# A change to a kernel

A Trainium2 kernel in Tile for eight cores. Each change is traced through the code before it is run; then its result is given, and at the end why.

## The inputs

From the reference program:

~~~python
D_MODEL = 1024
BATCH = 1
SEQ = 512
DEPTH = 2
CHUNK = 64
D_MIX = D_MODEL
GM_WIDTH = D_MIX // 2
GM_HEADS = 8
GM_HEAD_DIM = GM_WIDTH // GM_HEADS
GM_BLOCK = 128
SB_WIDTH = D_MIX - GM_WIDTH
SB_HEADS = 8
SB_HEAD_DIM = SB_WIDTH // SB_HEADS
SB_BLOCK = 128
IN_COLS = 2 * GM_WIDTH + 3 * SB_WIDTH
PEER_HEADS = 8
PEER_QUERY_DIM = 256
PEER_HALF = PEER_QUERY_DIM // 2
N_KEYS = 128
N_EXPERTS = N_KEYS * N_KEYS
PEER_TOPK = 16
PEER_BLOCK = 128
ADA_SCALE = 0.5
EPS = 1e-6
kernel_name = "hybrid_gmlp_stickbreaking_peer_adaln"
_drawn_inputs = setup_float32
def setup_float32(seed: int = 0) -> dict:
    key = jax.random.key(0)
    ks = jax.random.split(key, 20)
    f32 = jnp.float32
    nrm = lambda k, shape, s: jax.random.normal(k, shape, f32) * s
    L, D = DEPTH, D_MODEL
    return {
        "x": nrm(ks[0], (BATCH, SEQ, D), 1.0),
        "c": nrm(ks[1], (BATCH, D), 1.0),
        "ada_w": nrm(ks[2], (L, D, 6 * D), ADA_SCALE * D ** -0.5),
        "ada_b": nrm(ks[3], (L, 6 * D), 0.02),
        "norm_mix": 1.0 + nrm(ks[4], (L, D), 0.05),
        "norm_ffn": 1.0 + nrm(ks[5], (L, D), 0.05),
        "w_in": nrm(ks[6], (L, D, IN_COLS), D ** -0.5),
        "gm_ws": nrm(ks[7], (L, GM_HEADS, GM_BLOCK, GM_BLOCK), GM_BLOCK ** -0.5),
        "gm_bs": 1.0 + nrm(ks[8], (L, GM_HEADS, GM_BLOCK), 0.1),
        "gm_vnorm": 1.0 + nrm(ks[9], (L, GM_WIDTH), 0.05),
        "out_norm_a": 1.0 + nrm(ks[10], (L, GM_WIDTH), 0.05),
        "out_norm_b": 1.0 + nrm(ks[11], (L, SB_WIDTH), 0.05),
        "w_out": nrm(ks[12], (L, D_MIX, D), D_MIX ** -0.5),
        "peer_wq": nrm(ks[13], (L, D, PEER_HEADS * PEER_QUERY_DIM), D ** -0.5),
        "peer_k1": nrm(ks[14], (L, N_KEYS, PEER_HALF), PEER_HALF ** -0.5),
        "peer_k2": nrm(ks[15], (L, N_KEYS, PEER_HALF), PEER_HALF ** -0.5),
        "peer_u": nrm(ks[16], (L, N_EXPERTS, D), D ** -0.5),
        "peer_v": nrm(ks[17], (L, N_EXPERTS, D), PEER_HEADS ** -0.5),
        "final_norm": 1.0 + nrm(ks[18], (D,), 0.05),
    }
def setup_float32(seed=0):
    import zlib
    import numpy as np
    out = dict(_drawn_inputs(seed))
    spreads = {}
    factors = {'norm_ffn': 2.988, 'gm_vnorm': 4.664, 'out_norm_a': 3.31, 'out_norm_b': 3.27}
    for name, (base, spread) in spreads.items():
        noise = np.random.default_rng([zlib.crc32(name.encode()), seed]).standard_normal(out[name].shape)
        drawn = base * np.exp(spread * noise) if base else spread * noise
        out[name] = __import__('jax').numpy.asarray(drawn.astype(out[name].dtype))
    for name, factor in factors.items():
        out[name] = (out[name] * factor).astype(out[name].dtype)
    return out
def setup_inputs():
    return {k: jnp.asarray(v).astype(jnp.bfloat16) for k, v in setup_float32(0).items()}
~~~

## The kernel

This version passes the check below. Parts that the changes do not touch are left out, as marked.

~~~python
import heapq
import itertools
import concourse.bass as bass
from concourse import mybir
f32, bf, i32, u16 = mybir.dt.float32, mybir.dt.bfloat16, mybir.dt.int32, mybir.dt.uint16
AF = mybir.ActivationFunctionType
ALU = mybir.AluOpType
AX = mybir.AxisListType
W8 = ("core_a", "core_b", "hbm")
EPS = 1e-6
GROUPS = [list(range(8))]
L, D, NT = 2, 1024, 4
SKEW = 4.0
UX = 10
D0, D1, D2 = 3, 2, 1
PU0 = 15
PU1 = 15
HW = ("op", {"G": 1.11})
NACT, NEF, NEM, NGR = 3, 3, 2, 2
AHEAD = 3
RAW = 1
VWAIT = 11
NUN = 4
ADAEFF = 1.2
WARM = 65
UFIRST = True
D3 = 3
VW = 4
CP = ((0, 10, 20, 30), (40, 50, 60, 70))
VP = ((0, 10, 20, 30), (40, 50, 60, 70))
UP = ((0, 10, 20, 30), (40, 50, 60, 70))
def input_shard_spec():
    return {
        "gm_ws": (None, W8, None, None),
        "gm_bs": (None, W8, None),
        "gm_vnorm": (None, W8),
        "peer_wq": (None, None, W8),
        "peer_u": (None, W8, None),
        "peer_v": (None, W8, None),
    }
class Plan:
    LAT = 0.16
    def __init__(self, res):
        self.now, self.seq = 0.0, itertools.count()
        self.time, self.free_at, self.ready = [], {}, []
        self.res, self.blocked, self.events, self.waiters = dict(res), {}, set(), {}
    def spawn(self, gen, prio, at=None, pending=None):
        heapq.heappush(self.time, (self.now if at is None else at, next(self.seq), gen, prio, pending))
    def set(self, ev):
        self.events.add(ev)
        for gen, prio in self.waiters.pop(ev, []):
            self.spawn(gen, prio)
    def step(self, gen, prio, pending):
        while True:
            try:
                cmd, arg = pending or next(gen)
            except StopIteration:
                return
            pending = None
            if cmd == "op":
                self.ready.append((prio, next(self.seq), arg, gen))
                return
            if cmd == "wait":
                self.spawn(gen, prio, self.now + arg)
                return
            if cmd == "prio":
                prio = arg
            elif cmd == "get":
                if self.res[arg] > 0:
                    self.res[arg] -= 1
                else:
                    heapq.heappush(self.blocked.setdefault(arg, []), (prio, next(self.seq), gen))
                    return
            elif cmd == "put":
                if self.blocked.get(arg):
                    p, _, g = heapq.heappop(self.blocked[arg])
                    self.spawn(g, p)
                else:
                    self.res[arg] += 1
            elif cmd == "ev" and arg not in self.events:
                self.waiters.setdefault(arg, []).append((gen, prio))
                return
    def run(self):
        while self.time or self.ready:
            granted = True
            while granted:
                granted = False
                self.ready.sort(key=lambda r: r[:2])
                for n, (prio, _, opts, gen) in enumerate(self.ready):
                    free = [(c, e) for e, c in opts.items() if self.free_at.get(e, 0.0) <= self.now + 1e-9]
                    if free:
                        cost, eng = min(free, key=lambda f: (f[1] != "A", f))
                        del self.ready[n]
                        self.free_at[eng] = self.now + cost
                        heapq.heappush(self.time, (self.now + cost, next(self.seq), None, prio, None))
                        self.grant(gen, prio, eng, cost)
                        granted = True
                        break
            if not self.time:
                assert not self.ready
                break
            t, _, gen, prio, pending = heapq.heappop(self.time)
            self.now = max(self.now, t)
            if gen is not None:
                self.step(gen, prio, pending)
        assert not self.waiters and not any(self.blocked.values()), (self.waiters, self.blocked)
    def grant(self, gen, prio, eng, cost):
        try:
            nxt = gen.send(eng)
        except StopIteration:
            return
        self.spawn(gen, prio, self.now + cost + self.LAT, nxt)
def V(c):
    return "op", {"V": c}
def A(c):
    return "op", {"A": c}
def P(c):
    return "op", {"P": c}
def G(c):
    return "op", {"G": c}
def X(v, a):
    return "op", {"V": v, "A": a}
def VG(v, g):
    return "op", {"V": v, "G": g}
def GET(t):
    return "get", t
def PUT(t):
    return "put", t
def WAIT(d):
    return "wait", d
def EV(e):
    return "ev", e
def kernel(tc, ins, outs):
# ... lines 134 to 136 left out
    pid = sync.partition_id()
    plan = Plan({"pm": 4, "pu": 2, "pv": 2, "un": NUN, "ef": NEF, "em": NEM, "act": NACT, "gr": NGR, "DMA": 1,
                 "en": 1, "stick": 1, "mix": 2, "topk": 1, "gs": 1, "norm": 3, "pb": 2, "om": 1, "prm": 2})
    def cprio(l, j):
        return CP[l][j]
    with tc.sbuf_pool(name="const", bufs=1) as cp, \
# ... lines 143 to 145 left out
        def psum(shape, dt, tag, name):
            return pp.tile(shape, dt, tag=tag, bufs={"pu": 2, "pv": 2, "pm": 4}[tag], name=name)
        def pm(shape, dt=f32, name="pm"):
            return psum(shape, dt, "pm", name)
        warm = cp.tile([128, 1], f32, name="warm")
        vec.memset(warm[:], 0.0)
        act.activation(warm[:], warm[:], AF.Gelu_apprx_tanh)
        vrow = cp.tile([128, 128], bf, name="vrow")
# ... lines 154 to 156 left out
        def late_vectors():
            sync.dma_start(out=vrow2[0:16, :], in_=ins["norm_ffn"].rearrange("l (k p) -> (l k) p", p=128))
            sync.dma_start(out=vrow2[16:18, 0:64], in_=ins["out_norm_a"].rearrange("l (r c) -> r l c", c=64)[bass.ds(pid, 1), :, :])
            sync.dma_start(out=vrow2[16:18, 64:128], in_=ins["out_norm_b"].rearrange("l (r c) -> r l c", c=64)[bass.ds(pid, 1), :, :])
            sync.dma_start(out=vrow2[18:20, :], in_=ins["gm_bs"].rearrange("l h p -> (l h) p"))
            sync.dma_start(out=vrow2[20:28, :], in_=ins["final_norm"].rearrange("(k p) -> k p", p=128))
        vrow2 = cp.tile([64, 128], bf, name="vrow2")
        vec.memset(vrow2[:], 0.0)
        xin = wk.tile([128, 1024], bf, tag="un", bufs=NUN, name="xin")[0:64, 0:D]
        xsrc = ins["x"][0].rearrange("(j c i) d -> c j i d", j=4, c=8)
        def load_x():
            sync.dma_start(out=xin, in_=xsrc[bass.ds(pid, 1), :, :, :])
            sync.dma_start(out=vrow[8:20, :], in_=ins["ada_b"].rearrange("l (i r p) -> r (l i) p", r=8, p=128)[bass.ds(pid, 1), :, :])
        onesf = cp.tile([128, 128], f32, name="onesf")
        vec.memset(onesf[:], 1.0)
        identf = cp.tile([128, 128], f32, name="identf")
        pool_e.affine_select(out=identf[:], in_=onesf[:], pattern=[[-1, 128]], compare_op=ALU.is_equal,
                             fill=0.0, base=0, channel_multiplier=1)
        ident = cp.tile([128, 128], bf, name="ident")
        vec.tensor_copy(ident[:], identf[:])
        ones = cp.tile([128, 128], bf, name="ones")
        vec.memset(ones[:], 1.0)
        iota = cp.tile([128, 128], bf, name="iota")
        pool_e.iota(iota[:], pattern=[[1, 128]], base=0, channel_multiplier=0, allow_small_or_imprecise_dtypes=True)
        iota4 = cp.tile([128, 128, 4], bf, name="iota4")
        vec.tensor_copy(iota4[:], iota[:].unsqueeze(2).to_broadcast([128, 128, 4]))
        zer = cp.tile([128, 128], f32, name="zer")
        vec.memset(zer[:], 0.0)
        masknf = wk.tile([128, 128], f32, tag="h1", bufs=3, name="masknf")
        pool_e.affine_select(out=masknf[:], in_=zer[:], pattern=[[-1, 128]], compare_op=ALU.is_gt,
                             fill=-1e30, base=0, channel_multiplier=1)
        mhalf = cp.tile([128, 2], f32, name="mhalf")
        vec.memset(mhalf[:], -0.5)
        maskn = cp.tile([128, 128], bf, name="maskn")
        vec.tensor_copy(maskn[:], masknf[:])
        self32 = cp.tile([128, 16], f32, name="self32")
        vec.tensor_reduce(out=self32[:], in_=identf[:].rearrange("p (r i) -> p i r", i=16), axis=AX.X, op=ALU.add)
        sel = cp.tile([128, 16], bf, name="sel")
        vec.tensor_copy(sel[:], self32[:])
        issued = []
        def load(parts, depth, eff=1.0):
            yield GET("DMA")
            for nbytes, emit in parts:
                ins_ = emit()
                if ins_ is not None:
                    issued.append(ins_.ins)
                    if len(issued) > depth:
                        tc.add_manual_dep(issued[-1], issued[-1 - depth].name,
                                          mybir.DependencyInfo(mybir.DependencyClass.Sync, mybir.DependencyReason.DATA),
                                          reason="short DMA queues")
                dt = nbytes / 330e3 * eff
                yield WAIT(max(dt + 0.05, (dt + 2.0) / depth))
            yield PUT("DMA")
        adaw, w_in, w_out, wq, kT, wsT, vg = ({} for _ in range(7))
        uT, vt = {}, {}
        def load_ada(l, depth, parts):
            src = ins["ada_w"][l].rearrange("(k p) (i r c) -> r i p k c", p=128, i=6, r=8)
            for t in parts:
                a = wp.tile([128, 2, 8, 128], bf, tag=f"vt{4 * l + t}", bufs=1, name=f"adaw{l}_{t}")
                adaw[l, t] = a
                yield from load([(128 * 2048, lambda z=z: sync.dma_start(
                    out=a[:, z, :, :], in_=src[bass.ds(pid, 1), 2 * t + z, :, :, :])) for z in range(2)], depth, ADAEFF)
            if parts[0] == 0:
                plan.spawn(modulation(l, 0, 2), (0 if l == 0 else 500), plan.now + 2.0)
            if parts[-1] == 2:
                plan.spawn(modulation(l, 2, 6), (5 if l == 0 else 500), plan.now + 2.0)
        def load_in(l, depth):
            w = wp.tile([128, 8, 320], bf, tag="w_in", bufs=1, name=f"w_in{l}")
            src = ins["w_in"][l].rearrange("(k p) (g h c) -> g p k h c", p=128, g=5, h=8)
            for slot, g in enumerate((0, 1, 4, 2, 3)):
                if l == 0 and slot == 2:
                    yield EV(("sent", 0, 0))
                    yield WAIT(0.3)
                yield from load([(128 * 8 * 128, lambda: sync.dma_start(
                    out=w[:, :, slot * 64:slot * 64 + 64], in_=src[g, :, :, bass.ds(pid, 1), :]))], depth, 1.8)
            w_in[l] = w
            def small():
                vg[l] = wp.tile([128, 64], bf, tag="vg", bufs=2, name=f"vg{l}")
                sync.dma_start(out=vg[l][:], in_=ins["gm_vnorm"][l:l + 1, :].to_broadcast([128, 64]))
                wsr = wk.tile([128, 128], bf, tag="wsr", bufs=2, name=f"wsr{l}")
                sync.dma_start(out=wsr[:], in_=ins["gm_ws"][l, 0])
                plan.spawn(ws_transpose(l, wsr), 20, plan.now + 2.5)
            yield from load([(128 * 3 * 128, small)], depth)
        def ws_transpose(l, wsr):
            yield GET("pm")
            yield P(0.07)
            p = pm([128, 128], bf, "wsp")
            pe.transpose(p[:], wsr[:], ident[:])
            yield V(0.2)
            t = wp.tile([128, 128], bf, tag="wsT", bufs=2, name=f"wsT{l}")
            vec.tensor_copy(t[:], p[:])
            vec.memset(t[64:128, 0:64], 0.0)
            wsT[l] = t
            yield PUT("pm")
            plan.set(("mixw", l))
        def load_out(l, depth):
            wo = wp.tile([128, 1024], bf, tag="w_out", bufs=1, name=f"w_out{l}")
            so = ins["w_out"][l].rearrange("(ab r c) d -> ab r c d", ab=2, c=64)
            def emit():
                sync.dma_start(out=wo[0:64, :], in_=so[0, bass.ds(pid, 1), :, :])
                return sync.dma_start(out=wo[64:128, :], in_=so[1, bass.ds(pid, 1), :, :])
            yield from load([(128 * 2048, emit)], depth)
            w_out[l] = wo
            yield WAIT(2.0)
            plan.set(("w_out", l))
        def load_keys(l, depth):
            wq[l] = wp.tile([128, 8, 256], bf, tag="wq", bufs=1, name=f"wq{l}")
            src = ins["peer_wq"][l].rearrange("(k p) c -> p k c", p=128)
            yield from load([(128 * 2048, lambda z=z: sync.dma_start(out=wq[l][:, 4 * z:4 * z + 4, :], in_=src[:, 4 * z:4 * z + 4, :]))
                             for z in range(2)], depth)
            kr = []
            def emit2():
                for h, nm in enumerate(("peer_k1", "peer_k2")):
                    kr.append(wk.tile([128, 128], bf, tag="wsr", bufs=2, name=f"kr{l}{h}"))
                    sync.dma_start(out=kr[h][:], in_=ins[nm][l])
            yield from load([(128 * 512, emit2)], depth)
            plan.spawn(key_transpose(l, kr), 20, plan.now + 2.0)
        def key_transpose(l, kr):
            yield GET("pm")
            yield P(0.15)
            p = pm([128, 2, 128], bf, "wsp")
            for h in range(2):
                pe.transpose(p[:, h, :], kr[h][:], ident[:])
            yield X(0.25, 0.27)
            kT[l] = wp.tile([128, 2, 128], bf, tag="kT", bufs=2, name=f"kT{l}")
            vec.tensor_copy(kT[l][:], p[:])
            yield PUT("pm")
            plan.set(("keyw", l))
        def load_u(l, prio, depth, part):
            src = ins["peer_u"][l].rearrange("(e p) d -> p e d", p=128)
            for e in part:
                yield GET("un")
                un = wk.tile([128, 1024], bf, tag="un", bufs=NUN, name=f"un{l}_{e}")
                yield from load([(128 * 2048, lambda: sync.dma_start(out=un[:], in_=src[:, e, :]))], depth)
                plan.spawn(u_transpose(l, e, un, prio), prio, plan.now + 2.0)
        def u_transpose(l, e, un, prio):
            if l > 0 and e >= UX:
                yield EV(("u_free", l - 1, e))
            yield GET("pu")
            p = None
            for kk in range(2):
                yield P(0.27)
                if p is None:
                    p = psum([128, 8, 128], bf, "pu", "up")
                for k in range(4 * kk, 4 * kk + 4):
                    pe.transpose(p[:, k, :], un[:, 128 * k:128 * k + 128], ident[:])
            yield PUT("un")
            eng = yield X(0.6, 0.9)
            t = wp.tile([128, 8, 128], bf, tag=f"uT{e + 16 * (l > 0 and e < UX)}", bufs=1, name=f"uT{l}_{e}")
            (vec.tensor_copy if eng == "V" else act.copy)(t[:], p[:])
            uT[l, e] = t
            yield PUT("pu")
            plan.set(("uT", l, e))
        def load_v(l, depth, part=range(8)):
            src = ins["peer_v"][l].rearrange("(e p) d -> p e d", p=128)
            for e2 in part:
                if l > 0:
                    yield EV(("v_free", l - 1, e2))
                else:
                    yield EV(("ada", 0 if e2 < 4 else 1))
                t = wp.tile([128, 2, 1024], bf, tag=f"vt{e2}", bufs=1, name=f"vt{l}_{e2}")
                vt[l, e2] = t
                yield from load([(128 * 2048, lambda z=z: sync.dma_start(out=t[:, z, :], in_=src[:, 2 * e2 + z, :]))
                                 for z in range(2)], depth)
                plan.spawn(later(2.0, ("vt", l, e2)), 0)
        uses = {}
        def used(ev, n=NT):
            uses[ev] = uses.get(ev, 0) + 1
            if uses[ev] == n:
                plan.set(ev)
        def later(d, ev):
            yield WAIT(d)
            plan.set(ev)
        queued, triggers = [], []
        def behind(ins_, other):
            tc.add_manual_dep(ins_, other.name, mybir.DependencyInfo(mybir.DependencyClass.NoSync, mybir.DependencyReason.DATA),
                              reason="Pool's order")
        def in_order(bi):
            if queued:
                behind(bi.ins, queued[-1])
            queued.append(bi.ins)
        def exchange(dst, src, stream, **pat):
            with tc.collective(replica_groups=GROUPS, shared_outs=[dst], sems=1, stream=stream) as cc:
                (recv,) = cc.sems
                inc = cc.remote_dma_broadcast_einops(dst, src, remote_sem=recv, **pat)
                if len(triggers) >= AHEAD:
                    for signal in cc.barrier_signals[:1]:
                        behind(signal, triggers[-AHEAD])
                in_order(cc.triggers[-1])
                triggers.append(cc.triggers[-1].ins)
                cc.wait_inc(recv, inc, acquire=[dst])
        vcol = cp.tile([128, 64], f32, name="vcol")
        cact = cp.tile([128, 8], bf, name="cact")
        xt = [cp.tile([128, 8, 16], f32, name=f"x{j}") for j in range(NT)]
        mods = {}
        def vectors():
            yield WAIT(4.2)
            yield GET("pm")
            yield P(0.07)
            pvv = pm([128, 64], bf, "pvv")
            pe.transpose(pvv[:], vrow[0:64, :], ident[0:64, 0:64])
# ... lines 358 to 361 left out
            th = cp.tile([128, 8], f32, name="silu_t")
            act.activation(th[:], vcol[:, 0:8], AF.Tanh, scale=0.5)
            yield V(0.08)
            sil = cp.tile([128, 8], f32, name="sil")
            vec.scalar_tensor_tensor(sil[:], th[:], 1.0, vcol[:, 0:8], ALU.add, ALU.mult)
            yield V(0.08)
            vec.tensor_scalar(cact[:], sil[:], 0.5, None, ALU.mult)
            yield WAIT(0.0)
            plan.set("vec")
        def vectors2():
            yield WAIT(2.0)
            yield GET("pm")
            yield P(0.07)
            pvv = pm([128, 64], bf, "pvv")
            pe.transpose(pvv[:], vrow2[:], ident[0:64, 0:64])
            yield V(0.2)
            vec.tensor_copy(vcol[:, 36:64], pvv[:, 0:28])
            yield PUT("pm")
            plan.set("vec2")
        def tokens():
            yield WAIT(3.2)
            yield GET("pm")
            yield P(0.3)
# ... lines 385 to 387 left out
            for j in range(NT):
                yield V(0.2)
                vec.tensor_copy(xt[j][:], p[:, :, 16 * j:16 * j + 16])
                yield WAIT(0.0)
                plan.set(("x", j))
            yield PUT("pm")
        def modulation(l, i0, i1):
            yield EV("vec")
            n = i1 - i0
            yield GET("pm")
            yield P(8 * n * 0.03)
            p = pm([128, 8], f32, "pmod")
            for i in range(i0, i1):
                for k in range(8):
                    pe.matmul(p[:, i - i0:i - i0 + 1], lhsT=adaw[l, i // 2][:, i % 2, k, :],
                              rhs=cact[:, k:k + 1], start=(k == 0), stop=(k == 7))
            yield V(0.1)
            m = wk.tile([128, 4], f32, tag="msend", bufs=2, name=f"msend{l}_{i0}")
            vec.tensor_add(m[:, 0:n], p[:, 0:n], vcol[:, 8 + 6 * l + i0:8 + 6 * l + i1])
            yield PUT("pm")
            if i1 == 6:
                plan.set(("ada", l))
            me = cp.tile([128, 8, n], f32, name=f"mod{l}_{i0}")
            exchange(me[:], m[:, 0:n], "mod", repeat="R p f -> S p R f")
            plan.set(("sent", l, i0))
            yield WAIT(3.0 if l == 0 else 10.0)
            if i0 == 0:
                yield V(0.2)
                a1 = cp.tile([128, 8], f32, name=f"a1_{l}")
                vec.scalar_tensor_tensor(a1[:], me[:, :, 1], 1.0, vcol[:, 20 + 8 * l:28 + 8 * l], ALU.add, ALU.mult)
                mods[l] = dict(b1=me[:, :, 0], a1=a1[:])
                yield WAIT(0.0)
                plan.set(("mod", l))
            else:
                yield EV("vec2")
                yield EV(("mod", l))
                yield V(0.1)
                a2 = cp.tile([128, 8], f32, name=f"a2_{l}")
                vec.scalar_tensor_tensor(a2[:], me[:, :, 2], 1.0, vcol[:, 36 + 8 * l:44 + 8 * l], ALU.add, ALU.mult)
                mods[l].update(g1=me[:, :, 0], b2=me[:, :, 1], a2=a2[:], g2=me[:, :, 3])
                yield WAIT(0.0)
                plan.set(("mod2", l))
        def bc_k(ap, n):
            return ap.unsqueeze(1).to_broadcast([ap.shape[0], n, ap.shape[1]])
        def bc_in(ap, n):
            return ap.unsqueeze(2).to_broadcast([ap.shape[0], ap.shape[1], n])
        def rsqrt(ss, n, shape, nm, tag):
            yield V(0.08)
            x1 = wk.tile(shape, f32, tag="rs_x" + tag, bufs=3, name=f"rsx_{nm}")
            vec.tensor_scalar(x1[:], ss, 1.0 / n, EPS, ALU.mult, ALU.add)
            yield G(0.34 + 0.165 * shape[1])
            y = wk.tile(shape, f32, tag="rs_y" + tag, bufs=3, name=f"rsy_{nm}")
            in_order(pool_e.tensor_tensor(y[:], x1[:], mhalf[0:shape[0], 0:shape[1]], ALU.pow))
            return y[:]
        def spread(r, m, nm):
            yield G(0.3 * m)
            dg = wk.tile([16, m, 16], f32, tag=f"dg{m}", bufs=3, name=f"dg_{nm}")
            for i in range(m):
                in_order(pool_e.tensor_scalar(dg[:, i, :], identf[0:16, 0:16], r[:, i:i + 1], None, ALU.mult))
            yield GET("pm")
            yield P(0.12)
            p = pm([128, m, 16], f32, "prow")
            pe.matmul(p[:], lhsT=onesf[0:16, :], rhs=dg[:], start=True, stop=True)
            return p
        def rstd(src, n, nm):
            yield GET("norm")
            yield A(0.2)
            sq = wk.tile([128, 8, 16], bf, tag="xsq", bufs=3, name=f"xsq_{nm}")
# ... lines 456 to 464 left out
        def norm_h(l, j, a, b, tag):
            nm = f"{tag}{l}_{j}"
            h = wk.tile([128, 8, 16], bf, tag="h", bufs=3, name=f"h_{nm}")
            if a is not None:
                xa = wk.tile([128, 8, 16], f32, tag="h1", bufs=3, name=f"h1_{nm}")
# ... lines 470 to 478 left out
            else:
                h2 = wk.tile([128, 8, 16], f32, tag="h2", bufs=3, name=f"h2_{nm}")
# ... lines 481 to 487 left out
        def put_pm():
            yield PUT("pm")
        def scale_x(j, xa, a, done):
            yield V(0.2)
            vec.tensor_mul(xa[:], xt[j][:], bc_in(a, 16))
            yield WAIT(0.0)
            plan.set(done)
        def norm_ag(l, j, a, b, tag):
            nm = f"{tag}{l}_{j}"
            h = yield from norm_h(l, j, a, b, tag)
            yield GET("e" + tag)
            e = wk.tile([128, 8, 8, 16], bf, tag="e" + tag, bufs={"m": NEM, "f": NEF}[tag], name=f"e_{nm}")
            exchange(e[:], h[:], "ag" + tag + str(j % 2), repeat="R p k i -> S p R k i")
            yield WAIT(2.7)
            yield PUT("norm")
            return e
        def resid(j, p, g, nm, k0=0, k1=8):
            yield V(0.07 + 0.058 * (k1 - k0))
            t = wk.tile([128, 8, 16], f32, tag="res2", bufs=2, name=f"res_{nm}")
            vec.tensor_mul(t[:, k0:k1, :], p, bc_in(g[:, k0:k1], 16))
            vec.tensor_add(xt[j][:, k0:k1, :], xt[j][:, k0:k1, :], t[:, k0:k1, :])
        kT_s, sv_s = {}, {}
        def stick(l, j, hk, y, done):
            nm = f"{l}_{j}"
            if l not in kT_s:
                kT_s[l] = wk.tile([64, 512], bf, tag="kTs", bufs=2, name=f"kTs{l}")
# ... lines 514 to 521 left out
            qT = wk.tile([64, 128], bf, tag="qT", bufs=2, name=f"qT{nm}")
# ... lines 523 to 538 left out
            tht = wk.tile([128, 512], f32, tag="tht", bufs=1, name=f"tht{nm}")
# ... lines 540 to 542 left out
            keep = wk.tile([128, 512], f32, tag="keep", bufs=1, name=f"keep{nm}")
            if eng == "V":
                vec.tensor_scalar(keep[:, 0:Wd], tht[:, 0:Wd], -0.5, 0.5, ALU.mult, ALU.add)
            else:
                act.activation(keep[:, 0:Wd], tht[:, 0:Wd], AF.Copy, bias=0.5, scale=-0.5)
            cum = wk.tile([128, 516], f32, tag="cum", bufs=1, name=f"cum{nm}")
# ... lines 549 to 553 left out
            aw = wk.tile([128, 512], bf, tag="aw", bufs=2, name=f"aw{nm}")
# ... lines 555 to 561 left out
            aT = wk.tile([128, 512], bf, tag="aT", bufs=2, name=f"aT{nm}")
# ... lines 563 to 572 left out
            eng = yield X(0.13, 0.1)
            (vec.tensor_copy if eng == "V" else act.copy)(y[:, 64:128], pyb[:])
            yield PUT("pm")
            plan.set(done)
        def put_en(ev):
            yield EV(ev)
            yield PUT("en")
        def modulate(en, e, k, m, done):
            eng = yield X(0.26, 0.39)
            dst, src = en[:, k, :].rearrange("p (r i) -> p r i", i=16), e[:, :, k, :]
            if eng == "V":
                vec.tensor_scalar(dst, src, m["a1"][:, k:k + 1], m["b1"][:, k:k + 1], ALU.mult, ALU.add)
            else:
                act.activation(dst, src, AF.Identity, scale=m["a1"][:, k:k + 1], bias=m["b1"][:, k:k + 1])
            yield WAIT(0.0)
            plan.set(done)
        def half_ss(y, ss, ab, done):
            yield A(0.24)
            junk = wk.tile([128, 64], bf, tag="junk2", bufs=3, name="junk_y")
            act.activation(junk[:], y[:, 64 * ab:64 * ab + 64], AF.Square,
                           accum_out=ss[:, ab:ab + 1])
            plan.set(done)
        def mixer(l, j):
# ... lines 596 to 598 left out
            if raw:
                e = yield from norm_ag(l, j, None, None, "m")
                yield EV(("mod", l))
            else:
                yield EV(("mod", l))
                e = yield from norm_ag(l, j, mods[l]["a1"], mods[l]["b1"], "m")
# ... lines 605 to 607 left out
            y = wk.tile([128, 128], bf, tag="y", bufs=2, name=f"y{nm}")
            ss = wk.tile([128, 2], f32, tag="ss", bufs=2, name=f"ss{nm}")
# ... lines 610 to 613 left out
            en = wk.tile([128, 8, 128], bf, tag="en", bufs=1, name=f"en{nm}")
            if raw:
# ... lines 616 to 619 left out
                plan.spawn(stick(l, j, lambda k: en[:, k, :], y, ("stick", l, j)), n)
            else:
                eng = yield X(0.34, 0.95)
                (vec.tensor_copy if eng == "V" else act.copy)(
                    en[:].rearrange("p k (r i) -> p k r i", i=16), e[:].rearrange("p r k i -> p k r i"))
            yield GET("pm")
            yield P(0.8)
            puv = pm([128, 192], f32, "puv")
            for k in range(8):
                pe.matmul(puv[:], lhsT=en[:, k, :], rhs=w[:, k, 0:192], start=(k == 0), stop=(k == 7))
            used(("w_in_free", l), 2 * NT)
            if raw:
                plan.spawn(put_en(("k", l, j)), 0)
            else:
                yield PUT("en")
            yield A(0.16)
            guv = wk.tile([128, 128], f32, tag="guv", bufs=2, name=f"guv{nm}")
            act.activation(guv[:], puv[:, 0:128], AF.Gelu_apprx_tanh)
            yield V(0.13)
            sv = wk.tile([128, 64], bf, tag="sv", bufs=8, name=f"sv{nm}")
            vec.tensor_scalar(sv[:], puv[:, 128:192], 0.5, None, ALU.mult)
            sv_s[l, j] = sv
            yield PUT("pm")
            plan.set(("sv", l, j))
            yield A(0.24)
            junk = wk.tile([128, 64], f32, tag="junk", bufs=2, name=f"junk{nm}")
            ssv = wk.tile([128, 1], f32, tag="ssv", bufs=2, name=f"ssv{nm}")
            act.activation(junk[:], guv[:, 64:128], AF.Square, accum_out=ssv[:])
            rv = yield from rsqrt(ssv[:], 64, [128, 1], "v" + nm, "v")
            yield V(0.2)
            vh = wk.tile([128, 64], bf, tag="vh", bufs=2, name=f"vh{nm}")
            vec.scalar_tensor_tensor(vh[:], guv[:, 64:128], rv, vg[l][:], ALU.mult, ALU.mult)
            yield GET("pm")
            yield P(0.04)
            pz = pm([128, 64], f32, "pz")
            pe.matmul(pz[:], lhsT=wsT[l][:], rhs=vh[:], start=True, stop=True)
            yield V(0.2)
            vec.scalar_tensor_tensor(y[:, 0:64], pz[:], vcol[:, 54 + l:55 + l], guv[:, 0:64], ALU.add, ALU.mult)
            yield PUT("pm")
            plan.spawn(half_ss(y, ss, 0, ("ssa", l, j)), n)
            yield EV(("stick", l, j))
            plan.spawn(half_ss(y, ss, 1, ("ssb", l, j)), n)
            yield PUT("em")
            yield EV(("ssb", l, j))
            yield EV(("ssa", l, j))
            ssr = wk.tile([128, 8, 2], f32, tag="ssr", bufs=2, name=f"ssr{nm}")
            exchange(ssr[:], ss[:], "ss" + str(j % 2), repeat="R p f -> S p R f")
            yield WAIT(2.2)
            yield V(0.1)
            sst = wk.tile([128, 2], f32, tag="sst", bufs=2, name=f"sst{nm}")
            vec.tensor_reduce(out=sst[:], in_=ssr[:].rearrange("p r f -> p f r"), axis=AX.X, op=ALU.add)
            ry = yield from rsqrt(sst[:], 512, [128, 2], "y" + nm, "y")
            yield V(0.3)
            yn = wk.tile([128, 128], bf, tag="yn", bufs=2, name=f"yn{nm}")
            for ab in range(2):
                vec.tensor_scalar(yn[:, 64 * ab:64 * ab + 64], y[:, 64 * ab:64 * ab + 64], ry[:, ab:ab + 1], None, ALU.mult)
            yield GET("pm")
            yield P(0.07)
            py = pm([128, 128], bf, "py")
            pe.transpose(py[:], yn[:], ident[:])
            yield A(0.26)
            yT = wk.tile([128, 128], bf, tag="yT", bufs=2, name=f"yT{nm}")
            act.mul(yT[:], py[:], vcol[:, 52 + l:53 + l])
            yield PUT("pm")
            yield EV(("w_out", l))
            yield GET("om")
            om = wk.tile([128, 1024], bf, tag="om", bufs=1, name=f"om{nm}")
            for h in range(2):
                plan.spawn(out_part(l, yT, om, h, ("om", l, j, h)), n)
            for h in range(2):
                yield EV(("om", l, j, h))
            yield PUT("mix")
            yield GET("prm")
            prm = wk.tile([128, 1024], bf, tag="prm", bufs=2, name=f"prm{nm}")
            exchange(prm[:], om[:], "y" + str(j % 2), rearrange="R (S i) f -> S (R i) f")
            yield WAIT(2.9)
            yield PUT("om")
            yield GET("pm")
# ... lines 698 to 705 left out
        def out_part(l, yT, om, h, done):
            yield GET("pm")
            yield P(0.27)
            p = pm([128, 512], f32, "pop")
            pe.matmul(p[:], lhsT=yT[:], rhs=w_out[l][:, 512 * h:512 * h + 512], start=True, stop=True)
            used(("w_out_free", l), 2 * NT)
            eng = yield X(0.6, 0.48)
            (vec.tensor_copy if eng == "V" else act.copy)(om[:, 512 * h:512 * h + 512], p[:])
            yield PUT("pm")
            plan.set(done)
        def gate(l, j, e):
# ... lines 717 to 728 left out
            qs = wk.tile([128, 2, 128], bf, tag="qs", bufs=2, name=f"qs{nm}")
# ... lines 730 to 739 left out
            s = wk.tile([128, 2, 128], f32, tag="s", bufs=2, name=f"s{nm}")
            act.copy(s[:], psc[:])
            yield PUT("pm")
            vv = wk.tile([128, 2, 16], f32, tag="vv", bufs=2, name=f"vv{nm}")
            ii = wk.tile([128, 2, 16], u16, tag="ii", bufs=2, name=f"ii{nm}")
            s2 = wk.tile([128, 2, 128], f32, tag="s2", bufs=1, name=f"s2{nm}")
            yield V(0.42)
            for h in range(2):
                vec.max(vv[:, h, 0:8], s[:, h, :])
            yield V(0.82)
            for h in range(2):
# ... lines 751 to 754 left out
            for h in range(2):
                vec.max(vv[:, h, 8:16], s2[:, h, :])
            yield V(0.42)
            for h in range(2):
                vec.max_index(ii[:, h, 8:16], vv[:, h, 8:16], s2[:, h, :])
            yield V(0.42)
            cand = wk.tile([128, 16, 16], f32, tag="cand", bufs=1, name=f"cand{nm}")
            vec.tensor_add(cand[:], bc_in(vv[:, 0, :], 16), bc_k(vv[:, 1, :], 16))
            iib = wk.tile([128, 2, 16], bf, tag="iib", bufs=2, name=f"iib{nm}")
            vec.tensor_copy(iib[:], ii[:])
            cflat = cand[:].rearrange("p a b -> p (a b)")
            tv = wk.tile([128, 16], f32, tag="tv", bufs=2, name=f"tv{nm}")
            tp = wk.tile([128, 16], u16, tag="tp", bufs=2, name=f"tp{nm}")
            c2 = wk.tile([128, 256], f32, tag="c2", bufs=1, name=f"c2{nm}")
            yield V(0.34)
            vec.max(tv[:, 0:8], cflat)
            yield V(0.68)
            vec.match_replace(c2[:], tv[:, 0:8], cflat, -3.0e38)
            vec.max_index(tp[:, 0:8], tv[:, 0:8], cflat)
            yield V(0.34)
            vec.max(tv[:, 8:16], c2[:])
            yield V(0.48)
            vec.max_index(tp[:, 8:16], tv[:, 8:16], c2[:])
            dd = wk.tile([128, 16], f32, tag="dd", bufs=2, name=f"dd{nm}")
            vec.tensor_scalar(dd[:], tv[:], tv[:, 0:1], None, ALU.subtract)
            trip = wk.tile([128, 3, 16], bf, tag="trip", bufs=2, name=f"trip{nm}")
            plan.spawn(softmax(l, j, dd, trip), cprio(l, j), plan.now + 0.6)
            yield V(0.15)
            ab = wk.tile([128, 2, 16], u16, tag="ab", bufs=2, name=f"ab{nm}")
# ... lines 784 to 786 left out
            abf = wk.tile([128, 2, 16], bf, tag="abf", bufs=2, name=f"abf{nm}")
            vec.tensor_copy(abf[:], ab[:])
            eq = wk.tile([128, 2, 16, 16], bf, tag="eq", bufs=1, name=f"eq{nm}")
            pr = wk.tile([128, 2, 16, 16], bf, tag="pr", bufs=1, name=f"pr{nm}")
# ... lines 791 to 806 left out
            ts = wk.tile([16, 3, 128], bf, tag="ts", bufs=2, name=f"ts{nm}")
            act.copy(ts[:], pt[:])
            prr = wk.tile([128, 3, 16], bf, tag="prr", bufs=2, name=f"prr{nm}")
            exchange(prr[:], ts[:].rearrange("k q (s i) -> k q s i", i=16), "x" + str(j % 2), rearrange="R k q S i -> S (R k) q i")
            yield PUT("pm")
            yield WAIT(1.9)
            yield PUT("topk")
            yield GET("gs")
            gs = wk.tile([128, 8, 16, 16], bf, tag="gs", bufs=1, name=f"gs{nm}")
            done = []
            for q in range(4):
                oa = wk.tile([128, 128, 4], bf, tag="oa", bufs=2, name=f"oa{nm}{q}")
                ob = wk.tile([128, 128, 4], bf, tag="ob", bufs=2, name=f"ob{nm}{q}")
                tok = slice(4 * q, 4 * q + 4)
                yield V(0.335)
                vec.tensor_tensor(oa[:], iota4[:], bc_k(prr[:, 0, tok], 128), ALU.is_equal)
                plan.spawn(hot_weigh(oa, prr[:, 2, tok], ("oa", l, j, q)), cprio(l, j), plan.now + 0.4)
                yield V(0.335)
                vec.tensor_tensor(ob[:], iota4[:], bc_k(prr[:, 1, tok], 128), ALU.is_equal)
                plan.spawn(gate_rows(l, j, oa, ob, gs, q, ("g", l, j, q)), cprio(l, j), plan.now + 0.5)
            for q in range(4):
                yield EV(("g", l, j, q))
            yield GET("gr")
            gr = wk.tile([128, 8, 16, 16], bf, tag="gr", bufs=NGR, name=f"gr{nm}")
            exchange(gr[:], gs[:], "g" + str(j % 2), rearrange="R p S e i -> S p R e i")
            yield WAIT(3.2)
            yield PUT("gs")
            return gr
        def softmax(l, j, dd, trip):
            nm = f"{l}_{j}"
            yield A(0.11)
            tt = wk.tile([128, 16], f32, tag="tt", bufs=2, name=f"tt{nm}")
            act.activation(tt[:], dd[:], AF.Tanh, scale=0.5)
            yield V(0.08)
            den = wk.tile([128, 16], f32, tag="den", bufs=2, name=f"den{nm}")
            vec.tensor_scalar(den[:], tt[:], -1.0, 1.0, ALU.mult, ALU.add)
            yield V(0.17)
            rden = wk.tile([128, 16], f32, tag="rden", bufs=2, name=f"rden{nm}")
            vec.reciprocal(rden[:], den[:])
            yield V(0.09)
            ex = wk.tile([128, 16], f32, tag="ex", bufs=2, name=f"ex{nm}")
            se = wk.tile([128, 1], f32, tag="se", bufs=2, name=f"se{nm}")
            vec.scalar_tensor_tensor(ex[:], tt[:], 1.0, rden[:], ALU.add, ALU.mult, accum_out=se[:])
            yield V(0.08)
            rs = wk.tile([128, 1], f32, tag="rs", bufs=2, name=f"rs{nm}")
            vec.reciprocal(rs[:], se[:])
            yield V(0.14)
            vec.tensor_scalar(trip[:, 2, :], ex[:], rs[:], None, ALU.mult)
            yield WAIT(0.0)
            plan.set(("smax", l, j))
        def hot_weigh(oa, g, done):
            eng = yield HW
            if eng == "V":
                vec.tensor_mul(oa[:], oa[:], bc_k(g, 128))
            else:
                in_order(pool_e.tensor_mul(oa[:], oa[:], bc_k(g, 128)))
            yield WAIT(0.0)
            plan.set(done)
        def gate_rows(l, j, oa, ob, gs, q, done):
            yield EV(("oa", l, j, q))
            yield GET("pm")
            yield P(0.28)
            pg = pm([128, 4, 128], f32, "pg")
            for z in range(4):
                pe.matmul(pg[:, z, :], lhsT=ob[:, :, z], rhs=oa[:, :, z], start=True, stop=True)
            eng = yield X(0.6, 0.48)
            dst = gs[:, :, :, 4 * q:4 * q + 4].rearrange("p s e z -> p z (s e)")
            (vec.tensor_copy if eng == "V" else act.copy)(dst, pg[:])
            yield PUT("pm")
            plan.set(done)
        ats = {}
        def experts_in(l, j, e):
            yield GET("act")
            at = wk.tile([128, 16, 128], bf, tag="act", bufs=NACT, name=f"act{l}_{j}")
# ... lines 881 to 900 left out
        def experts_out(l, j, gr):
# ... lines 902 to 908 left out
            pb = wk.tile([128, 1024], bf, tag="pb", bufs=2, name=f"pb{nm}")
# ... lines 910 to 912 left out
            pr = wk.tile([128, 1024], bf, tag="prs", bufs=2, name=f"prs{nm}")
# ... lines 914 to 924 left out
            exchange(pr[:], pb[:], "p" + str(j % 2), rearrange="R (S i) f -> S (R i) f")
            yield WAIT(2.7)
            yield GET("pm")
            yield P(0.24)
# ... lines 929 to 934 left out
        def add_half(l, j, h, pb, pr):
# ... lines 936 to 938 left out
            exchange(pr[:, 512 * h:512 * h + 512], pb[:, 512 * h:512 * h + 512], "p" + str(h), rearrange="R (S i) f -> S (R i) f")
            yield WAIT(2.5)
            yield GET("pm")
            yield P(0.12)
# ... lines 943 to 948 left out
        def weigh(l, j, at, gr):
            for q in range(4):
                yield V(0.34)
                sl = at[:, 4 * q:4 * q + 4, :].rearrange("p e (r i) -> p e r i", i=16)
                vec.tensor_mul(sl, sl, gr[:, :, 4 * q:4 * q + 4, :].rearrange("p r e i -> p e r i"))
                yield WAIT(0.0)
                plan.set(("wa", l, j, q))
            yield PUT("gr")
        def half(l, j, h, at, pb):
            for q in range(4):
                yield EV(("wa", l, j, q))
            for e2 in range(VW):
                yield EV(("vt", l, e2))
            last = l == L - 1 and j == NT - 1
            if last and h:
# ... lines 964 to 966 left out
            for q in range(4):
                yield EV(("wa", l, j, q))
                for e2 in (2 * q, 2 * q + 1):
                    yield EV(("vt", l, e2))
                    yield P(0.53)
                    if p is None:
                        p = psum([128, 512], f32, "pv", "pv")
                    for e in (2 * e2, 2 * e2 + 1):
                        pe.matmul(p[:], lhsT=at[:, e, :], rhs=vt[l, e2][:, e % 2, 512 * h:512 * h + 512],
                                  start=(e == 0), stop=(e == 15))
                    if h == 1:
                        used(("v_free", l, e2))
            if last:
                plan.set(("pv", h))
            eng = yield X(0.6, 0.48)
            (vec.tensor_copy if eng == "V" else act.copy)(pb[:, 512 * h:512 * h + 512], p[:])
            yield PUT("pv")
            plan.set(("pb", l, j, h))
        od = out[0].rearrange("(j r i) d -> j (r i) d", j=4, r=8)
        def token_rstd(j):
            yield A(0.2)
            sq = wk.tile([128, 8, 16], bf, tag="xsq", bufs=3, name=f"xsq_m{L}_{j}")
# ... lines 989 to 999 left out
        def final(j):
# ... lines 1001 to 1003 left out
            h = wk.tile([128, 8, 16], bf, tag="h", bufs=3, name=f"h_m{L}_{j}")
            vec.tensor_mul(h[:], xt[j][:], bc_in(vcol[:, 56:64], 16))
            yield EV(("ss", j))
            fo = wk.tile([16, 8, 128], bf, tag="fo", bufs=1, name=f"fo{j}")
# ... lines 1008 to 1012 left out
            fa = wk.tile([128, D], bf, tag="prs", bufs=2, name=f"fa{j}")
            exchange(fa[:], fo[:].rearrange("p k c -> p (k c)"), "agm" + str(j % 2), repeat="R i f -> S (R i) f")
            yield WAIT(2.7)
            sync.dma_start(out=od[j], in_=fa[:])
            yield WAIT(2.0)
        def final_half(j, z, h, fo):
            yield GET("pm")
# ... lines 1020 to 1027 left out
            if eng == "V":
                vec.tensor_scalar(fo[:, 4 * z:4 * z + 4, :], p[:], fr[j], None, ALU.mult)
            else:
                act.mul(fo[:, 4 * z:4 * z + 4, :], p[:], fr[j])
            yield PUT("pm")
            plan.set(("fo", j, z))
        def chain(j):
            yield EV(("x", j))
            for l in range(L):
                n = l * NT + j
                yield "prio", cprio(l, j)
                yield from mixer(l, j)
                yield EV(("mod2", l))
                e = yield from norm_ag(l, j, mods[l]["a2"], mods[l]["b2"], "f")
                plan.spawn(experts_in(l, j, e), 1000 + UP[l][j])
                gr = yield from gate(l, j, e)
                yield from experts_out(l, j, gr)
            yield from final(j)
        def loads():
# ... lines 1047 to 1049 left out
            yield from load_in(0, 5)
            yield from load_ada(0, D0, (1, 2))
            yield from load([(16384, late_vectors)], D0)
            plan.spawn(loads_u0(), 0 if UFIRST else 2)
            yield WAIT(0.01)
            plan.spawn(vectors2(), 5)
            yield from load_out(0, D0)
            yield from load_keys(0, D0)
            if VWAIT:
                yield EV(("uT", 0, VWAIT))
            yield from load_v(0, D1, range(4))
            yield from load_ada(1, D1, (0, 1, 2))
            yield from load_v(0, D1, range(4, 8))
            plan.spawn(loads_u1(), 0)
            yield EV(("w_in_free", 0))
            yield from load_in(1, D1)
            yield EV(("w_out_free", 0))
            yield from load_out(1, D1)
        def loads_u0():
            yield from load_u(0, PU0, D0, range(16))
            yield from load_u(1, PU1, D0, range(UX))
        def loads_u1():
            yield from load_u(1, 1000, D2, range(UX, 16))
        def loads_k1():
            yield EV(("wq_free", 0))
            yield from load_keys(1, D2)
        def loads_v1():
            yield EV(("v_free", 0, 0))
            yield from load_v(1, D3)
        def keep_warm(t, until):
            yield GET("pv")
            if not until():
                d = psum([128, 512], f32, "pv", f"warm{t}")
                plan.spawn(warm_part(d, until, ("warm", t, 0)), 10 ** 6)
                plan.spawn(warm_part(d, until, ("warm", t, 1)), 10 ** 6, plan.now + 0.2)
                for h in range(2):
                    yield EV(("warm", t, h))
            yield PUT("pv")
        def warm_part(d, until, done):
            while not until():
                yield P(0.12)
                n = 128 if plan.now < 15.0 else 192
                pe.matmul(d[:, 0:n], lhsT=ones[:], rhs=iota4[:, 0:n // 4, :].rearrange("p a b -> p (a b)"), start=True, stop=True)
            plan.set(done)
        if WARM:
            plan.spawn(keep_warm(0, lambda: plan.now > WARM), 0, 1.0)
        plan.spawn(vectors(), 0)
        plan.spawn(loads(), 1)
# ... lines 1098 to 1101 left out
        with tc.manual_schedule(engines={mybir.EngineType.PE, mybir.EngineType.Activation, mybir.EngineType.DVE, mybir.EngineType.SP}):
            plan.run()
        print("planned", plan.now)
~~~

## The check

Each version is built for the chip and then run in the instruction-level simulator with its race detector on. The run must end, and the outputs must be finite and agree with the reference within bounds. A version can fail by a data race, a semaphore race, a deadlock, NaN or inf, wrong values, a read of memory that it has not written, or a refusal by the build. The simulator fills memory that was never written with NaN and refuses most reads of bytes that still belong to an earlier tile. Tile gives a tile its slot at its first write; tiles of one tag take their slots in the order in which the code first writes them, while other ready work may be reordered; a deadlock over slots is found when the kernel is built.

## Change 1, to the kernel above

~~~diff
--- before.py
+++ after.py
@@ -12,16 +12,17 @@
 L, D, NT = 2, 1024, 4
 SKEW = 4.0
 UX = 10
-D0, D1, D2 = 3, 2, 1
-PU0 = 15
-PU1 = 15
+D0, D1, D2 = 4, 3, 1
+PU0 = 5
+PU1 = 5
 HW = ("op", {"G": 1.11})
 NACT, NEF, NEM, NGR = 3, 3, 2, 2
 AHEAD = 3
 RAW = 1
-VWAIT = 11
+VWAIT = 8
 NUN = 4
-ADAEFF = 1.2
+ADAEFF = 1.85
+LATD = 2.9
 WARM = 65
 UFIRST = True
 D3 = 3
@@ -205,7 +206,7 @@
                                           mybir.DependencyInfo(mybir.DependencyClass.Sync, mybir.DependencyReason.DATA),
                                           reason="short DMA queues")
                 dt = nbytes / 330e3 * eff
-                yield WAIT(max(dt + 0.05, (dt + 2.0) / depth))
+                yield WAIT(max(dt + 0.1, (dt + 2.3) / depth))
             yield PUT("DMA")
         adaw, w_in, w_out, wq, kT, wsT, vg = ({} for _ in range(7))
         uT, vt = {}, {}
@@ -219,7 +220,7 @@
             if parts[0] == 0:
                 plan.spawn(modulation(l, 0, 2), (0 if l == 0 else 500), plan.now + 2.0)
             if parts[-1] == 2:
-                plan.spawn(modulation(l, 2, 6), (5 if l == 0 else 500), plan.now + 2.0)
+                plan.spawn(modulation(l, 2, 6), (5 if l == 0 else 500), plan.now + LATD)
         def load_in(l, depth):
             w = wp.tile([128, 8, 320], bf, tag="w_in", bufs=1, name=f"w_in{l}")
             src = ins["w_in"][l].rearrange("(k p) (g h c) -> g p k h c", p=128, g=5, h=8)
@@ -270,7 +271,7 @@
                     kr.append(wk.tile([128, 128], bf, tag="wsr", bufs=2, name=f"kr{l}{h}"))
                     sync.dma_start(out=kr[h][:], in_=ins[nm][l])
             yield from load([(128 * 512, emit2)], depth)
-            plan.spawn(key_transpose(l, kr), 20, plan.now + 2.0)
+            plan.spawn(key_transpose(l, kr), 20, plan.now + LATD)
         def key_transpose(l, kr):
             yield GET("pm")
             yield P(0.15)
@@ -288,7 +289,7 @@
                 yield GET("un")
                 un = wk.tile([128, 1024], bf, tag="un", bufs=NUN, name=f"un{l}_{e}")
                 yield from load([(128 * 2048, lambda: sync.dma_start(out=un[:], in_=src[:, e, :]))], depth)
-                plan.spawn(u_transpose(l, e, un, prio), prio, plan.now + 2.0)
+                plan.spawn(u_transpose(l, e, un, prio), prio, plan.now + LATD)
         def u_transpose(l, e, un, prio):
             if l > 0 and e >= UX:
                 yield EV(("u_free", l - 1, e))
@@ -318,7 +319,7 @@
                 vt[l, e2] = t
                 yield from load([(128 * 2048, lambda z=z: sync.dma_start(out=t[:, z, :], in_=src[:, 2 * e2 + z, :]))
                                  for z in range(2)], depth)
-                plan.spawn(later(2.0, ("vt", l, e2)), 0)
+                plan.spawn(later(LATD, ("vt", l, e2)), 0)
         uses = {}
         def used(ev, n=NT):
             uses[ev] = uses.get(ev, 0) + 1
~~~

### Trace

1. The diff, hunk by hunk.
 - Constants: `D0, D1, D2` go from 3, 2, 1 to 4, 3, 1; `PU0`, `PU1` from 15 to 5; `VWAIT` from 11 to 8; `ADAEFF` from 1.2 to 1.85; `LATD = 2.9` is new.
 - `load`: the planned wait becomes `max(dt + 0.1, (dt + 2.3) / depth)`.
 - `load_ada`: the spawn of `modulation(l, 2, 6)` moves to `plan.now + LATD`.
 - `load_keys`, `load_u`, `load_v`: the spawns of `key_transpose`, `u_transpose` and `later` move from 2.0 to `LATD`.
 - No tile, shape, tag, `bufs`, index or exchange pattern is edited. Tags reached through order: `un`, `uT*`, `vt*`, `wsr`, `pu`, `pm`, `w_in`, `w_out`, `wq`.

2. What the planner's numbers control. `Plan.run` is a discrete-event simulation at build time; its times decide the order in which Python emits instructions. `manual_schedule(engines={PE, Activation, DVE, SP})` keeps those engines in emission order. Data dependencies are Tile's: it tracks RAW, WAR and WAW by access history and generates the semaphores. So a wrong estimate of arrival makes an engine stall on a semaphore, not read early. Question: can `LATD` or `ADAEFF` make a read precede its data? The reader of `un` is emitted after its `dma_start` in every case, because `plan.spawn(u_transpose(...))` follows the `yield from load`. Tile waits for the DMA. This closes.

3. `load` with the new depth. `if len(issued) > depth: tc.add_manual_dep(issued[-1], issued[-1 - depth].name, ...Sync...)`. With depth 4, the fifth DMA recorded waits for the first; index `-1 - 4 = -5` exists when `len(issued) >= 5`. With depth 3, index -4 and `len >= 4`. The list is global across depths: a mix of 5 (load_in), 4, 3, 1 gives only edges to earlier entries, so no edge points forward. `small`, `emit2` and `late_vectors` return `None` and are skipped, as in the text. The DMA edges only relax (larger depth, fewer orderings). Correctness never rests on them for data: each destination tile has its own WAR tracked by Tile. D2 and D3 stay at 1 and 3.

4. DMA completion. The skill's DMA page says that two DMAs in flight which share a semaphore can let a wait pass early. Does a deeper queue expose that here? Semaphores for local DMAs are all Tile's, across its DMA-HW processors, and the kernel places none. `load_in(0, 5)` already runs five in flight, so depth 4 stays inside the number of outstanding loads that this code issues elsewhere. No line in the diff changes a semaphore; exchange semaphores are per `cc`.

5. `un` slots. `load_u` does `GET("un")` with `un: NUN = 4`, tag `un` bufs 4; the `xin` tile also uses tag `un` at the start. First trips: `xin` occupies slot 0; `un0_0..2` take three more; `un0_3` takes the slot of `xin`. Whether the planner reserves a token for `xin` lies in `tokens`, partly left out. Tile's release of `xin` depends on its readers (the transposes of `tokens`, at 3.2 in the plan). If `un0_3`'s DMA is emitted on SP before the transposes of `xin` are emitted on PE, the release would follow an instruction later in the emission. SP would wait for PE; does PE wait for anything behind that DMA on SP? The transposes of `xin` need `load_x`, issued earlier on SP. PE work ahead of them would have to need a later SP load. `load_u(0)` starts after `load_in(0,5)`, whose slot-2 wait needs `("sent", 0, 0)`, set by `modulation(0,0,2)`; that stands after two `load_in` slices at `1.8`, and `load_ada` parts. Tokens emit at around 3.2 plus, well before. The order closes.

6. Priority change 15 to 5. `u_transpose(l, e, un, prio)` now competes for PE, V/A and the `pu` tokens at 5. `CP[0]` is 0, 10, 20, 30, so transposes now outrank chains 1, 2, 3 but not chain 0. Its resources: `EV(("u_free", l-1, e))` only if `l > 0 and e >= UX`; those are loaded by `loads_u1` with prio 1000, unaltered. Then `GET("pu")`, PE, `PUT("un")`, `X`, `PUT("pu")`. `un` is held while waiting for `pu`. `pu` holders (up to the left-out users in experts) are released by work that must progress. Resource cycles: `un` holder waits for `pu`; whether a `pu` holder waits for `un` depends on `experts_in`, partly left out, but no printed line gets `un` other than `load_u`. The plan asserts at the end `not self.waiters and not any(self.blocked.values())`.

7. `uT` tiles. Tag `uT{e + 16 * (l > 0 and e < UX)}`, bufs 1: tags 0 to 15 for layer 0, 16 to 25 for layer 1 with e < 10. Layer 1 with e 10 to 15 reuses tags 10 to 15 behind `("u_free", 0, e)`. So an earlier `load_u(1, PU1, D0, range(UX))` touches distinct slots; no new overlap.

8. `VWAIT = 8`: `EV(("uT", 0, 8))` must be set by someone: e runs 0..15, and `plan.set(("uT", l, e))` sets it. `loads_u0` is spawned before `load_out`, independent of `loads` apart from the `DMA` token, which is taken and put within each `load`. `load_keys` happens before the wait, as formerly. Then `load_v(0, D1, range(4))` needs `("ada", 0)`, set in `modulation(0, 2, 6)` after its matmuls read `adaw[0, 0..2]` on tags vt0 to vt2. vt3 is free. `load_ada(1)` uses tags vt4 to vt6; `load_v(0, ..., 4..8)` waits for `("ada", 1)`, which `modulation(1, 2, 6)` sets. Before it sets that event, that generator waits on `vec` only and gets `pm`, and is spawned within `load_ada` before `load_v` resumes. Progress holds.

9. Does `LATD` invert anything in modulation? `modulation(l,2,6)` is now planned at 2.9 rather than 2.0 after; `("ada", l)` arrives 0.9 later. It waits for `("mod", l)` only after its exchange. Question: can the order of the two "mod" exchanges differ between cores? All eight cores run one emitted program, so the sequence is the same on each. `in_order` and `behind` chain Pool triggers in emission order, and `behind(signal, triggers[-AHEAD])` points to an older trigger. Reordering between streams by the new timing stays consistent with emission order on every engine.

10. `wsr` ring, bufs 2: writers are `wsr0`, `kr00`, `kr01`, then `wsr1`, `kr10`, `kr11`. `kr01` takes the slot of `wsr0`... slot order: wsr0 slot 0, kr00 slot 1, kr01 slot 0. Its DMA needs the `wsT0` transpose, spawned at `plan.now + 2.5` from `small`, in `load_in(0)`. Between are five more `load_ada`/late/out/wq loads: four ada pieces of 262144 bytes take at least 4 × (0.794 × 1.85 + 0.1) = 6.3, so the transpose is emitted first. Later, `wsr1` needs `kr00`'s transpose, now 2.9 after emit2; `load_v`, `load_ada(1)` and `EV(("w_in_free", 0))` stand between. `kr10` waits for `wq_free`, and there `wsr1` and `kr` of layer 1 contend: `kr10`, `kr11` follow either order. If `kr10`, `kr11` come before `wsr1`, `wsr1` reuses `kr10`'s slot, whose transposes come 2.9 after. If SP emits `wsr1`'s DMA first, SP stalls until PE runs that transpose, which PE reaches unless blocked by later SP loads.

11. Following that possibility: between `emit2` of layer 1 and its `key_transpose`, 2.9 planned µs pass, and PE instructions emitted in that gap could depend on SP loads issued after `wsr1`. Each such consumer is emitted at least about 2.0 after its own load's wait (for example `u_transpose` at `LATD`), and keys precede, so `key_transpose` at priority 20 would nearly always be emitted first. The `vt` and `un` consumers use the same `LATD`, later-issued. No certain cycle is found.

12. `pm` has 4 banks' worth of tokens matched to bufs 4; `pu` and `pv` 2 each, total 8 banks. Untouched. Space is unaltered since no tile changes.

13. Weighing. Every changed value feeds the planner or relaxes a DMA throttle; data hazards stay Tile's. The residual hazard is a slot deadlock from changed emission order (most plausible in `wsr` or `un`), possible rather than certain, and the planner's own tokens cover most rings. The riskiest new access is the DMA of `un` entries issued deeper, closed by `GET("un")` with `PUT("un")` after the transposes are emitted. The forecast is a pass.

Verdict before the run: it passes the check (chance of passing: 86 in 100).

### Result

The version read memory that it had not written, or went out of bounds.

~~~text
concourse.bass_interp.WorkerFailure: Worker process crashed during simulation: 1 (exit code 1), 4 (exit code 1), 5 (exit code 1), 6 (exit code 1), 8 (exit code 1)
Worker 1 raised RuntimeError: Attempt to read data for sbuf tensor vcol_144 (id: 22) accessed memory that's uninitialized
(The other workers' errors are in this exception's `raised`, and on stderr.)
~~~

## Trying a fix

The message says worker 1 read unwritten bytes of `vcol`; the other workers' errors are not shown. Only `vectors2` writes `vcol[:, 36:64]`, then sets "vec2". `modulation` waits for it before reading from column 36, but `mixer` reads `vcol[:, 54 + l:55 + l]` and later `52 + l` with no printed wait. `ADAEFF = 1.85` and the 0.1 allowance plan each of the four ada pieces ahead of `late_vectors` at about 1.57 instead of 1.0, so `vectors2` moves some 2.3 later, likely behind the first mixer's read. Tile cannot order a read after a write emitted later. This repair supplies the missing event before column 54, and before `GET("pm")`, so that the waiting mixer holds no `pm` token, which `vectors2` needs. Column 52 and the final norm columns follow in the same chain.

~~~diff
--- before.py
+++ after.py
@@ -651,4 +651,5 @@
             vh = wk.tile([128, 64], bf, tag="vh", bufs=2, name=f"vh{nm}")
             vec.scalar_tensor_tensor(vh[:], guv[:, 64:128], rv, vg[l][:], ALU.mult, ALU.mult)
+            yield EV("vec2")
             yield GET("pm")
             yield P(0.04)
~~~

The event is set after the copy into columns 36 to 63 is emitted, so every later read of them has a writer before it and Tile adds the wait. The waiting mixer holds no `pm` token at that point, and `vectors2` needs nothing that a mixer keeps. No tile, slot or semaphore count changes. What remains is a shifted emission order, which could expose a slot deadlock or a race that the crash hid; that is judged less likely than a pass. Chance of passing: 88 in 100.

The patched version passed the check.

The patched version passes, with every part of change 1 kept, and it was not run on a chip. The run bears out that the wait closes the fault; it does not measure the planned times. The patch cures the fault; since the wait stands before `GET("pm")`, the `pz` matmul, which does not read `vcol`, is held back too. "Only `vectors2` writes" holds for the printed lines; it guesses at the left-out ones. No other printed place needs mending.

## Why change 1 failed

Tile makes an edge only from an access to one emitted earlier, and `manual_schedule` keeps the Vector engine in emission order, so a read emitted before its only write gets no wait. The planner's event is what fixes that order, and the printed `pz` lines of `mixer` have none.

The kernel before the change has the same unguarded read; only the order that its planned times gave protected it. A chip running change 1 would compute with whatever bytes that column held; this was not run.

The trace in hindsight. Step 2 went wrong: "a wrong estimate of arrival makes an engine stall on a semaphore, not read early". It tested only `un`, whose reader is spawned by its loader, and extended that to every tile. Planned time also decides whether a reader is emitted before its writer. Step 9 looked only inside `modulation` and at the order of its exchanges, and its "0.9 later" leaves out the growth of the ada pieces that precede the spawn. Step 13's "data hazards stay Tile's" repeats the error. No step listed the readers of `vcol` from column 36 on, which the patched version guards with one event.

Step 3 is right that the DMA edges "only relax", but it did not work out the planned waits: those of the ada pieces at `D0` grew, while those of the `peer_u` loads at `D0` and the `peer_v` loads at `D1` shrank. Step 8 has `modulation(0, 2, 6)` read `adaw[0, 0]`; it reads only `adaw[0, 1]` and `adaw[0, 2]`, which decided nothing. Step 10's slot for `kr01` and its contention of `wsr1` with `kr10` decided nothing here.

To carry over. When a change moves planned times in a kernel whose planner fixes emission order, list each reader of a tile written by a separate generator and check that an event set after the write, a chain of such events or the code's own order puts the write before the read.
